# A change to a kernel

A Trainium2 kernel in raw Bass. Each change is traced through the code before it is run; then its result is given, and at the end why.

## The inputs

From the reference program:

~~~python
D_MODEL = 1024
BATCH = 1
SEQ = 512
DEPTH = 1
DEC_BATCH = 8
DEC_SEQ = 16
PAST_LEN = 512
CHUNK = 64
N_MEM = 256
EPS = 1e-6
GDN_HEADS = 4
GDN_DK = 128
GDN_DV = 128
GDN_CONV = 4
GDN_QK = GDN_HEADS * GDN_DK
GDN_V = GDN_HEADS * GDN_DV
GDN_CONV_DIM = 2 * GDN_QK + GDN_V
SC_DIM = 256
SC_GROUPS = 4
SC_CONV = 3
SB_HEADS = 4
SB_DH = 64
SB_W = SB_HEADS * SB_DH
SB_BLOCK = 128
D_MIX = GDN_V + SC_DIM + SB_W
IN_SIZES = (GDN_QK, GDN_QK, GDN_V, GDN_V, GDN_HEADS, GDN_HEADS,
            SC_DIM, SC_DIM, SC_DIM, SB_W, SB_W, SB_W)
D_IN = 2 * GDN_QK + 2 * GDN_V + 2 * GDN_HEADS + 3 * SC_DIM + 3 * SB_W
MEM_HEADS = 4
MEM_DH = 128
MEM_W = MEM_HEADS * MEM_DH
D_FF = 2816
FFN_CONV = 3
kernel_name = "hybrid_streaming_encoder_step"
F32 = jnp.float32
~~~

The reference program's inputs, by name, type and shape:

~~~text
x_prompt: float32 [1, 512, 1024]
x_sample: float32 [8, 16, 1024]
mem_prompt: float32 [1, 256, 1024]
state_gdn: float32 [1, 8, 4, 128, 128]
cache_gdn_conv: float32 [1, 8, 3, 1536]
cache_sc_conv: float32 [1, 8, 2, 256]
cache_sb_k: float32 [1, 8, 512, 4, 64]
cache_sb_v: float32 [1, 8, 512, 4, 64]
cache_mem_k: float32 [1, 8, 256, 4, 128]
cache_mem_v: float32 [1, 8, 256, 4, 128]
cache_ffn_conv: float32 [1, 8, 2, 2816]
norm_mix_g: float32 [1, 1024]
w_in: float32 [1, 1024, 3592]
gdn_conv_w: float32 [1, 4, 1536]
gdn_A_log: float32 [1, 4]
gdn_dt_bias: float32 [1, 4]
gdn_norm_g: float32 [1, 128]
sc_conv_w: float32 [1, 3, 256]
sc_norm_g: float32 [1, 256]
sb_norm_g: float32 [1, 256]
w_mix_out: float32 [1, 1024, 1024]
norm_mem_g: float32 [1, 1024]
mem_in_norm_g: float32 [1, 1024]
w_mq: float32 [1, 1024, 512]
w_mk: float32 [1, 1024, 512]
w_mv: float32 [1, 1024, 512]
mq_norm_g: float32 [1, 128]
mk_norm_g: float32 [1, 128]
w_mo: float32 [1, 512, 1024]
norm_ffn_g: float32 [1, 1024]
w_gate: float32 [1, 1024, 2816]
w_up: float32 [1, 1024, 2816]
ffn_conv_w: float32 [1, 3, 2816]
w_down: float32 [1, 2816, 1024]
~~~

## The kernel

This version passes the check below. Parts that the changes do not touch are left out, as marked.

~~~python
# ... lines 1 to 6 stand in the diff
ACT = mybir.ActivationFunctionType
AX = mybir.AxisListType
P = 128
D_MODEL, SEQ, DEC_BATCH, DEC_SEQ, PAST_LEN = 1024, 512, 8, 16, 512
KD = D_MODEL // P
TOK = SEQ + DEC_BATCH * DEC_SEQ
PT = SEQ // P
NT = TOK // P
HALF = TOK // 2
N_MEM, EPS = 256, 1e-6
HEADS, DK = 4, 128
GDN_DIM = 3 * HEADS * DK
SC_DIM, SB_W, SB_DH = 256, 256, 64
D_IN = 3592
D_FF = 2816
FT = D_FF // P
GAB = 2048
# ... lines 24 to 29 stand in the diff
BLOCK = 64
LM_RING = 10
X_PARTS = 4
SAMPLE_LEVELS = 4
LANE_SIZES = (("w8", 64), ("cacheT", 288), ("cacheS", 32), ("gmk", 128), ("gcw", 48), ("scw", 6), ("gout", 8), ("gmq", 1),
              ("dtb", 4), ("alog", 4))
# ... lines 36 to 41 left out
EARLY = 1152
# ... lines 43 to 48 left out
CQ = R3 + 16 * TOK * 4
KT = CQ + 2 * TOK * 4
YB = KT + 2 * TOK * 4
TILE = 2048
# ... lines 53 to 55 left out
def hybrid_step(nc, A, O):
    ctx = ExitStack()
    with ctx:
        at_r5 = [R5]
        def at(name, shape, offset, dt=F32):
            return nc.alloc_sbuf_tensor_at(name, shape, dt, offset=offset)
        def keep(name, shape, dt=F32):
            n = 4
            for s in shape[1:]:
                n *= s
            t = at(name, shape, at_r5[0], dt)
            at_r5[0] += (n + 31) // 32 * 32
            return t
        def sem(name):
            return ctx.enter_context(nc.semaphore(name))
        def spread(ap, axis, shape):
            return ap.unsqueeze(axis).to_broadcast(shape)
# ... lines 73 to 76 left out
        scr = [at(f"scr{n}", [P, HEADS, P], R0 + 2048 * n) for n in range(10)]
# ... lines 78 to 98 left out
        mkraw = [at(f"mkraw{n}", [P, 2, 512], R1 + 12288 + 4096 * n if n < 7 else EARLY) for n in range(DEC_BATCH)]
        kmT = [at(f"kmT{n}", [P, HEADS, N_MEM], EARLY + 4096 * n if n < 3 else R5 + 3328 + 4096 * (n - 3) if n < 5
# ... lines 101 to 103 left out
        smp_vn, smp_o = [at(f"smp{n}", [P, HEADS, P], R1 + TILE * (4 + n)) for n in range(2)]
        rsrc = [[at(f"rsrc{n}{m}", [P, HEADS, P], CQ + TILE * (2 * n + m)) for m in range(2)] for n in range(2)]
        sqG = [at(f"sqG{n}", [P, TOK], CQ + TOK * 4 * n) for n in range(2)]
# ... lines 107 to 114 stand in the diff
        wraw = [at(f"wraw{n}", [P, BLK], R2 + BLK * 4 * n) for n in range(3)]
        wlo = [at(f"wlo{n}", [P, BLK], R2 + BLK * 4 * n, F32R) for n in range(3)]
        whi_gate = at("whi_gate", [P, BLK], EARLY + 4096, F32R)
        whi = [at(f"whi{n}", [P, BLK], R2 + BLK * 4 * (3 + n), F32R) for n in range(2)]
        qkvz = at("qkvz", [P, 16, TOK], R3)
# ... lines 120 to 157 left out
        ident = keep("ident", [P, P])
        ones = keep("ones", [P, P])
# ... lines 160 to 167 left out
        own8 = keep("own8", [P, DEC_BATCH])
# ... lines 169 to 171 left out
        epsc = keep("epsc", [P, 1])
        nA = keep("nA", [P, HEADS])
# ... lines 174 to 178 left out
        gmk, gcw, scw = lane("gmk", DK), lane("gcw", 12, 4), lane("scw", 2, 3)
        gout, gmq, dtb, alog = lane("gout", 8), lane("gmq", 1), lane("dtb", HEADS), lane("alog", HEADS)
        stat = keep("stat", [P, 3, 40])
        gains = keep("gains", [P, 2, KD])
        mstat = keep("mstat", [P, 4, NT, HEADS])
        gba = keep("gba", [P, NT, 8])
# ... lines 185 to 191 stand in the diff
        etotS = keep("etotS", [P, HEADS, DEC_BATCH])
        cst = keep("cst", [P, 12, 27])
        scst = keep("scst", [P, 2, 18])
# ... lines 195 to 199 left out
        bank = [ctx.enter_context(nc.psum_tensor(f"bank{b}", [P, 512], F32)) for b in range(8)]
        bank_full = [sem(f"bank_full{b}") for b in range(8)]
        bank_free = [sem(f"bank_free{b}") for b in range(8)]
        w_loaded = [sem(f"w_loaded{n}") for n in range(3)]
# ... lines 204 to 211 stand in the diff
            "max_ready", "prob_ready", *[f"mc_loaded{n}" for n in range(DEC_BATCH)],
            *[f"mv_loaded{n}" for n in range(DEC_BATCH)], "om_hi", "qz_ready", "ffn_conv", "ffn_silu", "ahi_ready",
            "alo_ready", "out_sb", "out_mk", "out_mv", "out_rows", "out_frows", "out_pstate", "out_sstate",
            "out_y", "dve_chain", "act_chain", "pool_chain")}
        def flat(t):
            return t[:, :, :].rearrange("p a b -> p (a b)")
# ... lines 218 to 232 left out
        def tri(i):
            return uptri if i < PT else up16
# ... lines 235 to 239 left out
        use = {}
# ... lines 241 to 245 left out
        def filled(eng, key):
            b, n = use[key]
            eng.wait_ge(bank_full[b], n)
            return b
        def evacuated(eng, key):
            b, n = use[key]
            eng.wait_ge(bank_free[b], n)
# ... lines 253 to 258 left out
        def lo_cut(eng, i):
            mine = sum(on_dve(j) == on_dve(i) for j in range(i + 1))
            eng.wait_ge(s["w_lo_dve" if on_dve(i) else "w_lo_ready"], mine)
        def passed(eng, key):
            kind, what = ends[key]
            if kind == "bank":
                filled(eng, what)
            else:
                eng.wait_ge(s["kstep"], what)
# ... lines 268 to 276 left out
        B_SC, B_SX = [cols(A["w_in"], SCOL + SC_DIM * n) for n in (1, 2)]
        B_QKV = [cols(A["w_in"], 256 * n) for n in range(6)]
        B_Z = [cols(A["w_in"], 256 * n) for n in (6, 7)]
        B_SB = cols(A["w_in"], SCOL)
# ... lines 281 to 293 left out
        NI = 20
        SB_ITEMS = [("p", h, i) for h in (0, 1) for i in range(PT)] + [("s", p, None) for p in range(4)] \
            + [("p", h, i) for h in (2, 3) for i in range(PT)]
        N_S = 2 * PT
        TILES_AT = [list(range(NT)) if l < SAMPLE_LEVELS else list(range(PT)) for l in range(LEVELS)]
        GN = (4, 5, 6, 7, 0, 1, 2, 3)
        UNITS = [(name, i, c, h) for name, i in [("sC", B_SC), ("sx", B_SX)] + [(("qkv", n), b) for n, b in enumerate(B_QKV)]
                 for c in range(2) for h in range(2)]
        EVENTS = NI + DEEP
# ... lines 303 to 308 stand in the diff
        block = ctx.enter_context(nc.Block())
        @block.tensor
        def _(pe):
            T = nc.tensor
            def take(key, long=False, at=None):
                at = "long" if long else at or ring[0]
                b = rings[at][ring_at[at] % len(rings[at])]
                ring_at[at] += 1
                turns[b] += 1
                use[key] = (b, turns[b])
                if turns[b] > 1:
                    pe.wait_ge(bank_free[b], turns[b] - 1)
                return b
            def done(ins, key):
                ins.then_inc(bank_full[use[key][0]], 1)
            def step(ins, key):
                ins.then_inc(s["kstep"], 1)
# ... lines 326 to 344 left out
            def across_half(name, i, h):
# ... lines 346 to 348 left out
                for c in range(2):
                    b = take((name, c, h))
                    for k in range(KD):
                        cs = slice(c * P, (c + 1) * P)
# ... lines 353 to 359 left out
            def unit(name, i, c, h, at="bulk"):
# ... lines 361 to 363 left out
                hs, cs = slice(h * HALF, (h + 1) * HALF), slice(c * P, (c + 1) * P)
# ... lines 365 to 373 left out
            def fill():
                unit(*next(fills), at="few")
# ... lines 376 to 401 left out
            def rows_tiles(name, half, blks, left, ts):
# ... lines 403 to 405 left out
                for i in blks:
# ... lines 407 to 409 left out
                    for b, t in zip(bs, ts):
                        tt = slice(t * P, (t + 1) * P)
# ... lines 412 to 530 left out
            pe.wait_ge(s["w8_ready"], 2)
# ... lines 532 to 539 left out
            def turn_gates():
# ... lines 541 to 543 left out
                for t in range(NT):
                    ins = T.transpose(bank[b][:, 8 * t:8 * t + 8], gT[0:8, t * P:(t + 1) * P], ident[0:8, 0:8])
                done(ins, ("gates", 2))
            def turn_keys():
                for t in range(NT):
                    evacuated(pe, ("ck", 0, t))
                for hp in range(2):
                    for g, ts in enumerate(((0, 1, 2, 3), (4,))):
                        b = take(("kT", hp, g))
# ... lines 553 to 558 stand in the diff
                unit(name, i, c, h)
# ... lines 560 to 565 stand in the diff
                    for hp in range(2):
                        for g in range(2):
# ... lines 568 to 572 left out
                    turn_values(back)
                if valued is not None:
# ... lines 575 to 622 stand in the diff
                        ins = T.matmul(packed(b)[half64(g), h, :], left[half64(g), h, :], right[half64(g), h, :],
                                       start=True, stop=True)
                return ins
            def turn_vk(i):
                tt = slice(i * P, (i + 1) * P)
                for name, f0 in (("Vt", 8), ("Kt", 4)):
                    b = take((name, i))
                    for h in range(HEADS):
                        ins = T.transpose(bank[b][:, h * P:(h + 1) * P], qkvz[:, f0 + h, tt], ident[:, :])
# ... lines 632 to 722 left out
            for i in range(PT):
                tt = slice(i * P, (i + 1) * P)
# ... lines 725 to 781 left out
            def memory_rows(name, blks, part, bs, behind=lambda kk: None):
                lo_cut(pe, blks[part])
                wh, wl = wv(whi, blks[part]), wv(wlo, blks[part])
                for kk in range(4):
                    k = 4 * part + kk
                    for t in range(2):
                        o, tt = bank[bs[t]][:, :], slice(t * P, (t + 1) * P)
# ... lines 789 to 1068 left out
        def _(pool):
            G = nc.gpsimd
            chain = [0]
            def link(ins):
                chain[0] += 1
                ins.then_inc(s["pool_chain"], 1)
                pool.wait_ge(s["pool_chain"], chain[0])
# ... lines 1076 to 1082 left out
            def cut_lo(i):
                pool.wait_ge(s["w_hi_ready"], i + 1)
                G.tensor_tensor(wv(wlo, i), wv(wraw, i), wv(whi, i).bitcast(F32), ALU.subtract)\
                    .then_inc(s["w_lo_ready"], 1)
# ... lines 1087 to 1165 left out
            for h in range(HEADS):
                if h >= 2:
                    filled(pool, ("dSs", h - 2, 1))
                G.tensor_tensor(vmask[h % 2][:, :, :], spread(smp_vn[:, h, :], 1, [P, DEC_BATCH, P]),
                                spread(own8[:, :], 2, [P, DEC_BATCH, P]), ALU.mult).then_inc(s["vm_ready"], 1)
# ... lines 1171 to 1181 left out
        def _(act_e):
# ... lines 1183 to 1185 left out
            def link(ins):
                chain[0] += 1
                ins.then_inc(s["act_chain"], 1)
                e.wait_ge(s["act_chain"], chain[0])
            def cut_hi(i):
                e.wait_ge(w_loaded[i % 3], 16 * (i // 3 + 1))
                if i == B_GU[0][0]:
                    filled(e, ("ms", PT, 1))
                elif i >= 2:
                    passed(e, i - 2)
                V(wv(whi, i), wv(wraw, i), ACT.Copy).then_inc(s["w_hi_ready"], 1)
            def rstd(col, n=1, width=D_MODEL, sem="rstd_ready"):
                link(V(stat[:, 1, col:col + n], stat[:, 0, col:col + n], ACT.Ln, bias=epsc[:, :], scale=1.0 / width))
                V(stat[:, 2, col:col + n], stat[:, 1, col:col + n], ACT.Exp, scale=-0.5).then_inc(s[sem], 1)
            def hi_part(kind, n, dst):
                for g in range(2):
                    b = filled(e, (kind, n, g))
                    V(dst[:, 4 * g:4 * g + 4], quad(b), ACT.Copy).then_inc(s["h_hi_ready"], 1)
# ... lines 1204 to 1207 left out
            V(whi[0][:, BLK // 2:BLK], wraw[0][:, BLK // 2:BLK], ACT.Copy).then_inc(s["w_hi_ready"], 1)
            e.wait_ge(s["gains_loaded"], 16)
            for p in range(X_PARTS):
                e.wait_ge(s[f"x_loaded{p}"], 16)
                for k in (2 * p, 2 * p + 1):
                    V(xhi[:, k, :], xT[:, k, :], ACT.Copy, scale=gains[:, 0, k:k + 1]).then_inc(s["xhi_ready"], 1)
                if p == 3:
                    e.wait_ge(s["sqs_ready"], 2)
                V(sqx[SQX[p]][:, :, :], xT[:, 2 * p:2 * p + 2, :], ACT.Square).then_inc(s["sqx_ready"], 1)
# ... lines 1217 to 1222 left out
            V(rx[:, :], rx[:, :], ACT.Exp, scale=-0.5).then_inc(s["rx_ready"], 1)
            for k in range(KD):
                e.wait_ge(s["hf_ready"], k + 1)
                V(hhi[:, k, :], xT[:, k, :], ACT.Copy).then_inc(s["hhi_ready"], 1)
# ... lines 1227 to 1229 left out
            V(w8hi[:, :, :], w8raw[:, :, :], ACT.Copy).then_inc(s["w8_ready"], 1)
# ... lines 1231 to 1235 left out
            def gate(ct):
                e.wait_ge(s["conv_done"], ct + 3)
                V(cb[ct % 2][:, PAD:PAD + TOK], qkvz[:, ct, :], ACT.Sigmoid).then_inc(s["sig_ready"], 1)
            def conv_half(ct, key, h):
                t = cb[ct % 2]
                b = filled(e, key)
                if h == 0:
                    V(t[:, PAD:PAD + HALF], bank[b][:, 0:HALF], ACT.Copy).then_inc(bank_free[b], 1)
                    return
                V(t[:, PAD + HALF:PAD + SEQ], bank[b][:, 0:SEQ - HALF], ACT.Copy)
                V(conv_s(t)[:, :, PAD:], bank[b][:, SEQ - HALF:HALF].rearrange("p (b t) -> p b t", b=DEC_BATCH),
                  ACT.Copy).then_inc(bank_free[b], 1)
# ... lines 1248 to 1262 stand in the diff
                w = (i + 1) * P if kind == "p" else 640
                if n >= DEEP:
# ... lines 1265 to 1267 left out
                    else:
                        passed(e, ("av", n - DEEP))
                for g, (c0, c1) in enumerate(((640 - w, 640),) if kind == "p" else ((0, 512), (512, 640))):
# ... lines 1271 to 1273 left out
                    V(att_m[n % DEEP][:, c0:c1], z, ACT.Sigmoid, scale=-scale).then_inc(bank_free[b], 1)
            def sb_turned(n):
                nb = SB_ITEMS[n][2] + 1 if SB_ITEMS[n][0] == "p" else 5
                for g in range(at_banks(n)):
                    b = filled(e, ("AT", n, g))
                    w = min(4, nb - 4 * g) * P
                    V(att_t[n % DEEP][:, 512 * g:512 * g + w], bank[b][:, 0:w], ACT.Copy).then_inc(bank_free[b], 1)
            def to_sbuf_half(dst, key, h):
                b = filled(e, key)
                V(dst[:, h * HALF:(h + 1) * HALF], bank[b][:, 0:HALF], ACT.Copy).then_inc(bank_free[b], 1)
            def to_sbuf(dst, keys):
                for h in range(2):
                    to_sbuf_half(dst, keys[h], h)
            b = filled(e, ("rcol", 0))
            V(rcol[:, :], bank[b][:, 0:8 * NT].rearrange("p (t e) -> p t e", e=8)[:, :, 0], ACT.Copy).then_inc(bank_free[b], 1)
            evacuated(e, ("rcol", 0))
            for t in range(NT):
                b = filled(e, ("ck", 0, t))
                V(ckv[:, t, :], bank[b][:, :], ACT.Copy, scale=rcol[:, t:t + 1]).then_inc(bank_free[b], 1)
# ... lines 1293 to 1298 stand in the diff
                        b = filled(e, ("kT", hp, g))
                        V(kT[:, hp, c0:c0 + w], bank[b][:, 0:w], ACT.Copy).then_inc(bank_free[b], 1)
            def to_yc(hp):
                b = filled(e, ("oc", hp))
                V(yc[:, hp, 0:SEQ], bank[b][:, :], ACT.Copy).then_inc(bank_free[b], 1)
            def samples_to_yc():
                b = filled(e, ("oc", 2))
                for h2 in range(2):
                    r = slice(64 * h2, 64 * h2 + 64)
# ... lines 1308 to 1311 left out
            def values_out(n):
# ... lines 1313 to 1316 left out
                V(ovs[x % 2][:, :], bank[b][:, 0:P], ACT.Copy).then_inc(bank_free[b], 1)
            for u, (name, i, c, h) in enumerate(UNITS):
# ... lines 1319 to 1323 left out
                elif name != "sx":
                    if h == 0 and ct < 2:
                        e.wait_ge(s["conv_done"], ct + 1)
                    elif h == 0:
                        e.wait_ge(s["silu_done"], ct - 1)
# ... lines 1329 to 1331 left out
                if u in EVENT_AT:
# ... lines 1333 to 1339 left out
                    if valued == N_S - 1:
                        e.wait_ge(s["conv_done"], 2)
                        to_yc(0)
                    if back == N_S + 3:
# ... lines 1344 to 1406 stand in the diff
            e.preload_act_table_set(LN_EXP)
            for l in range(1, LEVELS - 1):
                for i in TILES_AT[l]:
                    b = filled(e, ("Y", l, i))
                    V(Xb[i][:, :, :], packed(b), ACT.Copy).then_inc(bank_free[b], 1)
                if l == 4:
                    cut_hi(B_OUT[0][0])
            upper, lower = half64(0), half64(1)
            for i in range(PT):
                b = filled(e, ("X", LEVELS - 2, i))
                V(Xb[i][upper, :, :], packed(b)[upper, :, :], ACT.Copy).then_inc(bank_free[b], 1)
            for i in range(PT):
                b = filled(e, ("Y", LEVELS - 1, i))
                V(Xb[i][lower, :, :], packed(b)[lower, :, :], ACT.Copy, scale=-1.0).then_inc(bank_free[b], 1)
# ... lines 1421 to 1432 left out
            def vn_part(i):
                b = filled(e, ("vn", i))
                V((smp_vn if i == PT else scr[8 + i % 2])[:, :, :], quad(b), ACT.Copy).then_inc(bank_free[b], 1)
            def o_part(i):
                b = filled(e, ("o", i) if i < PT else ("oT", 0))
                V(qkvz[:, 0:HEADS, i * P:(i + 1) * P], quad(b), ACT.Copy).then_inc(bank_free[b], 1)
            def group_rms(n):
                if n >= 2:
                    e.wait_ge(s["y_ready"], n - 1)
                for h in range(2):
                    b = filled(e, ("gn", n, h))
                    V(rG[n % 2][:, h * HALF:(h + 1) * HALF], bank[b][:, 0:HALF], ACT.Ln, bias=epsc[:, :],
                      scale=1.0 / (DK if GN[n] < 4 else SB_DH)).then_inc(bank_free[b], 1)
                evacuated(e, ("gn", n, 1))
                V(rG[n % 2][:, :], rG[n % 2][:, :], ACT.Exp, scale=-0.5).then_inc(s["rf_ready"], 1)
            def y_hi(n):
                e.wait_ge(s["y_ready"], n + 1)
                V(mxhi[:, GN[n], :], mixed(GN[n]), ACT.Copy).then_inc(s["yhi_ready"], 1)
# ... lines 1451 to 1453 left out
            for i in range(PT):
# ... lines 1455 to 1461 left out
                elif i == 1:
                    b = filled(e, ("o", PT))
                    V(smp_o[:, :, :], quad(b), ACT.Copy).then_inc(bank_free[b], 1)
# ... lines 1465 to 1497 left out
            for t in range(2):
# ... lines 1499 to 1503 left out
                rstd(17 + 4 * t, HEADS, DK, sem="mk_rstd")
# ... lines 1505 to 1531 left out
            def soft(i):
# ... lines 1533 to 1535 left out
                for h in range(HEADS):
                    b = filled(e, ("ms", i, h // 2)) if h % 2 == 0 else b
                    ins = V(probs[i % 2][:, h, :], bank[b][:, (h % 2) * N_MEM:(h % 2 + 1) * N_MEM], ACT.Exp,
                            bias=mstat[:, 1, i, h:h + 1], scale=mscale, accum_out=mstat[:, 2, i, h:h + 1])
# ... lines 1540 to 1626 left out
        def _(dve):
            V = nc.vector
            chain = [0]
            def link(ins):
                chain[0] += 1
                ins.then_inc(s["dve_chain"], 1)
                dve.wait_ge(s["dve_chain"], chain[0])
            def cut_lo(i):
                dve.wait_ge(s["w_hi_ready"], i + 1)
                V.tensor_tensor(wv(wlo, i), wv(wraw, i), wv(whi, i).bitcast(F32), ALU.subtract)\
                    .then_inc(s["w_lo_dve"], 1)
# ... lines 1638 to 1650 left out
            def hidden_lo(k):
                dve.wait_ge(s["hhi_ready"], k + 1)
                V.tensor_tensor(hlo[:, k, :], xT[:, k, :], hhi[:, k, :].bitcast(F32), ALU.subtract).then_inc(s["hlo_ready"], 1)
            def token_lo(k):
                dve.wait_ge(s["xhi_ready"], k + 1)
                V.scalar_tensor_tensor(out=xlo[:, k, :], in0=xT[:, k, :], scalar=gains[:, 0, k:k + 1],
                                       in1=xhi[:, k, :].bitcast(F32), op0=ALU.mult, op1=ALU.subtract).then_inc(s["xlo_ready"], 1)
# ... lines 1658 to 1670 left out
            dve.wait_ge(s["w_hi_ready"], 1)
            V.tensor_tensor(wlo[0][:, first:BLK], wraw[0][:, first:BLK], whi[0][:, first:BLK].bitcast(F32), ALU.subtract)\
                .then_inc(s["w_lo_dve"], 1)
# ... lines 1674 to 1707 left out
            for h in range(2):
                b = filled(dve, ("gates", h))
                V.tensor_copy(gT[:, h * HALF:(h + 1) * HALF], bank[b][0:8, 0:HALF]).then_inc(bank_free[b], 1)
# ... lines 1711 to 1732 left out
            def gdn_conv(ct):
                t = cb[ct % 2]
                if ct >= 2:
                    dve.wait_ge(s["silu_done"], ct - 1)
# ... lines 1737 to 1739 left out
                conv(t, qkvz[:, ct, :], gcw[:, ct, :], 4, cst[:, ct, :], 3).then_inc(s["conv_done"], 1)
            def silu(ct):
# ... lines 1742 to 1758 stand in the diff
                pads(t, cacheS[:, c, :], 2)
                for h in range(2):
                    evacuated(dve, ("sC", c, h))
                b = filled(dve, keys[0])
                V.tensor_tensor(t[:, PAD:PAD + HALF], bank[b][:, 0:HALF], scC[:, c, 0:HALF], ALU.mult)\
                    .then_inc(bank_free[b], 1)
                b = filled(dve, keys[1])
                V.tensor_tensor(t[:, PAD + HALF:PAD + SEQ], bank[b][:, 0:SEQ - HALF], scC[:, c, HALF:SEQ], ALU.mult)
# ... lines 1767 to 1771 left out
                conv(t, yb[:, c, :], scw[:, c, :], 3, scst[:, c, :], 2).then_inc(s["conv_done"], 1)
            def gate_yb(c, h):
                b = filled(dve, ("sB", c, h))
                hs = slice(h * HALF, (h + 1) * HALF)
                V.tensor_tensor(yb[:, c, hs], yb[:, c, hs], bank[b][:, 0:HALF], ALU.mult).then_inc(bank_free[b], 1)
            def weights(n):
# ... lines 1778 to 1789 left out
                mr = m[:, 640 - w:640][:, ::-1]
                link(V.tensor_tensor_scan(mr, mr, ones[:, 0:1].to_broadcast([P, w]), 1.0, ALU.mult, ALU.mult))
# ... lines 1792 to 1808 stand in the diff
                    cut_lo(i + 1)
# ... lines 1810 to 1815 stand in the diff
                    gdn_conv(ct)
                if u in EVENT_AT and EVENT_AT[u] < NI:
# ... lines 1818 to 1848 stand in the diff
            for i in range(NT):
                tt = slice(i * P, (i + 1) * P)
                if i + 1 < NT:
                    decay_part(i + 1)
                dve.wait_ge(s["small_exp"], i + 1)
                V.tensor_tensor(bege[:, i, :], bege[:, i, :], beta[:, i, :], ALU.mult)
                dve.wait_ge(s["dtu_ready"], i + 1)
                d = scr[8 + i % 2][:, :, :]
                b = filled(dve, ("qk", i))
# ... lines 1858 to 1874 stand in the diff
            def vk_part(i):
                b = filled(dve, ("Vt", i))
                slots = (smp_v, smp_kb, smp_kd) if i == PT else (scr[i % 2], scr[2 + i % 2], scr[4 + i % 2])
                if 2 <= i < PT:
                    filled(dve, ("dS", i - 2))
                V.tensor_tensor(slots[0][:, :, :], quad(b), spread(beta[:, i, :], 2, [P, HEADS, P]), ALU.mult)\
# ... lines 1881 to 1886 left out
            def turn_blocks(i):
                V.transpose(flat(Xb[i]), flat(XTb[i])).then_inc(s["xb_ready"], 1)
# ... lines 1889 to 1891 left out
            for l in range(1, LEVELS - 1):
                if l == 1:
                    gate_yb(1, 0)
                for i in TILES_AT[l]:
                    b = filled(dve, ("dX", l, i))
                    if l < last_level(i):
                        V.tensor_tensor(XTb[i][:, :, :], XTb[i][:, :, :], packed(b), ALU.subtract).then_inc(bank_free[b], 1)
# ... lines 1899 to 1970 left out
            def add_res(name, half, t):
                b = filled(dve, (name, half, t))
                c = slice(512 * half, 512 * half + 512)
                V.tensor_tensor(xres[:, t, c], xres[:, t, c], bank[b][:, :], ALU.add).then_inc(bank_free[b], 1)
# ... lines 1975 to 2176 left out
def kernel(**inputs):
# ... lines 2178 to 2184 left out
    for name, a in given.items():
        arrays[f"in_{name}"] = _np.ascontiguousarray(a)
        A[name] = nc.dram_tensor(f"in_{name}", a.shape, F32, kind="ExternalInput").ap()
# ... lines 2188 to 2197 left out
~~~

## The check

Each version is built for the chip and then run in the instruction-level simulator with its race detector on. The run must end, and the outputs must be finite and agree with the reference within bounds. A version can fail by a data race, a semaphore race, a deadlock, NaN or inf, wrong values, a read of memory that it has not written, or a refusal by the build. The simulator fills memory that was never written with NaN and refuses most reads of bytes that still belong to an earlier tile. The race detector takes semaphore waits and drains, with what follows from them, as order. Queue order serves between TensorE's matmuls and transposes, except in the row-tile case below; on another engine it does not order a compute instruction's write after an earlier compute instruction's read, whatever the distance. It also counts as data races, when nothing orders them, two engines on one PSUM bank and 32-partition quadrant, reads included; two matmuls from different row tiles of one tiling mode into one bank and quadrant; and two Pool instructions in which different Q7 cores both read or both write the same 16 partitions, the cores being counted from each operand's start partition. A wait on an engine's compute instruction covers its earlier compute instructions. Most reads of SBUF or PSUM bytes last written under another tensor's name are refused, padding included.

## Change 1, to the kernel above

~~~diff
--- before.py
+++ after.py
@@ -1,6 +1,7 @@
 import concourse.bass as bass
 from concourse import mybir
 from contextlib import ExitStack
+import math
 F32 = mybir.dt.float32
 F32R = mybir.dt.float32r
 ALU = mybir.AluOpType
@@ -24,6 +25,7 @@
 SCOL = GAB + 2 * HEADS
 CKCOL = SCOL + 3 * SC_DIM + SB_W
 PAD = 3
+RMAX = 14.0
 RING = 6
 BLK = 2048
 LEVELS = 7
@@ -107,8 +109,7 @@
         rG = [at(f"rG{n}", [P, TOK], KT + TOK * 4 * n) for n in range(2)]
         mxhi = at("mxhi", [P, KD, TOK], R3 + 4 * TOK * 4, F32R)
         mxlo = at("mxlo", [P, KD, TOK], R1, F32R)
-        sqA = [at(f"sqA{n}", [P, TOK], EARLY + 2560 * n) for n in range(2)]
-        rA = [at(f"rA{n}", [P, TOK], EARLY + 5120 + 2560 * n) for n in range(2)]
+        sqA = [at(f"sqA{n}", [P, TOK], EARLY + 2560 * n) for n in range(4)]
         gT = at("gT", [8, TOK], YB)
         sqM = [at(f"sqM{n}", [P, TOK], R3 + 30720 + 2560 * n) for n in range(2)]
         rM = [at(f"rM{n}", [P, TOK], R3 + 35840 + 2560 * n) for n in range(2)]
@@ -185,7 +186,10 @@
         beta = keep("beta", [P, NT, HEADS])
         gdec = keep("gdec", [P, NT, HEADS])
         gtmp = keep("gtmp", [P, 4, NT, HEADS])
-        gcs = keep("gcs", [P, NT, 3, HEADS])
+        gcs = keep("gcs", [P, NT, 4, HEADS])
+        lnr = keep("lnr", [P, NT, 8])
+        ratio = keep("ratio", [P, NT, HEADS])
+        gown = keep("gown", [P, HEADS, DEC_BATCH])
         kdec = keep("kdec", [P, NT, HEADS])
         bege = keep("bege", [P, NT, HEADS])
         etot = keep("etot", [P, NT, HEADS])
@@ -204,8 +208,8 @@
         s = {n: sem(n) for n in (
             "eps_ready", "ident_ready", "consts", "small_loaded", "gains_loaded", *[f"x_loaded{n}" for n in range(X_PARTS)], "ones_ready", "xhi_ready", "xlo_ready", "sqx_ready", "sqs_ready", "rx_ready",
             "hf_ready", "hhi_ready", "hlo_ready", "mrow_loaded", "memT_loaded", "mem_hi", "mem_lo", "mk_rstd", "pz_ready", "rstd_ready", "xn_ready", "h_hi_ready",
-            "w_hi_ready", "w_lo_ready", "w_lo_dve", "w8_ready", "kstep", "conv_done", "sig_ready", "silu_done", "sq_ready", "rinv_ready",
-            "l2_done", "gates", "gates_act", "rhs_ready", "dif_ready", "dt_ready", "dtu_ready", "small_exp",
+            "w_hi_ready", "w_lo_ready", "w_lo_dve", "w8_ready", "kstep", "conv_done", "sig_ready", "silu_done", "sq_ready", "sq_summed",
+            "l2_ready", "ratio_act", "ratio_ready", "decay_row", "decay_src", "beta_src", "gates", "gates_act", "dif_ready", "dt_ready", "dtu_ready", "small_exp",
             "lt_ready", "xt0_ready", "xb_ready", "xt_zero", "lb_ready", "lm_ready", "kd_ready", *[f"vc_loaded{n}" for n in range(DEC_BATCH)],
             *[f"kc_loaded{n}" for n in range(DEC_BATCH)], "yb_ready", "apart_zero", "apart_ready", "A_ready", "q_blocks", "past_ready", "st_loaded", "vm_ready", "sqf_ready", "rf_ready", "y_ready",
             "yhi_ready", "ylo_ready", "xres_loaded", "gm_loaded", "f_loaded", "qsq_ready", "qr_ready", "qm_ready",
@@ -303,6 +307,8 @@
         FIRST_EVENT = 3
         EVENT_AT = {FIRST_EVENT + e * (len(UNITS) - 1 - FIRST_EVENT) // (EVENTS - 1): e for e in range(EVENTS)}
         assert len(EVENT_AT) == EVENTS
+        SQUARE_AT = {u: c for c, u in enumerate((22, 23, 24, 25, 27, 28, 29, 30))}
+        SUMS_AT = {26: (0, 1, 2, 3), 31: (4, 5, 6, 7)}
         FILL = [(("z", n), b, c, h) for n, b in enumerate(B_Z) for c in range(2) for h in range(2)] \
             + [("sB", B_SB, c, h) for c in range(2) for h in range(2)]
         LM_ORDER = [(l, i) for l in range(1, LEVELS - 1) for i in TILES_AT[l]]
@@ -553,6 +559,19 @@
                         for j, t in enumerate(ts):
                             ins = T.transpose(bank[b][:, j * P:(j + 1) * P], ckv[:, t, hp * P:(hp + 1) * P], ident[:, :])
                         done(ins, ("kT", hp, g))
+            def square_sums(cs):
+                if cs[0] == 0:
+                    take(("l2", 0), long=True)
+                b = use[("l2", 0)][0]
+                for c in cs:
+                    pe.wait_ge(s["sq_ready"], c + 1)
+                    for t in range(NT):
+                        ins = T.matmul(bank[b][:, 8 * t + c:8 * t + c + 1], sqA[c % 4][:, t * P:(t + 1) * P], ones[:, 0:1],
+                                       start=True, stop=True)
+                if cs[-1] == 7:
+                    done(ins, ("l2", 0))
+                else:
+                    ins.then_inc(s["sq_summed"], 1)
             pe.wait_ge(s["consts"], 1)
             ring[0] = "woven"
             for u, (name, i, c, h) in enumerate(UNITS):
@@ -560,6 +579,8 @@
                 if u == 1:
                     turn_gates()
                     turn_keys()
+                if u in SUMS_AT:
+                    square_sums(SUMS_AT[u])
                 if u not in EVENT_AT:
                     continue
                 if EVENT_AT[u] == 0:
@@ -575,48 +596,46 @@
                     values(valued)
                 if scored is not None:
                     scores(scored)
-            def squares(c):
-                pe.wait_ge(s["sq_ready"], c + 1)
-                for h in range(2):
-                    b = take(("l2", c, h))
-                    done(T.matmul(bank[b][:, 0:HALF], ones[:, :], sqA[c % 2][:, h * HALF:(h + 1) * HALF],
-                                  start=True, stop=True), ("l2", c, h))
             ring[0] = "gdn"
-            for c in range(8):
-                if c % 2 == 0:
-                    fill()
-                squares(c)
-            pe.wait_ge(s["gates"], 1)
             def decay_rows(i):
                 b = take(("gcol", i))
                 T.matmul(bank[b][:, 0:4], (uptri if i < PT else up16)[:, :], gdec[:, i, :], start=True, stop=True)
+                if i == PT:
+                    T.matmul(bank[b][:, 8:8 + HEADS * DEC_BATCH], ones[:, :], flat(gown), start=True, stop=True)
                 done(T.matmul(bank[b][:, 4:8], (ones if i < PT else same16)[:, :], gdec[:, i, :],
                               start=True, stop=True), ("gcol", i))
-                pe.wait_ge(s["rhs_ready"], 2 * i + 1)
+                pe.wait_ge(s["decay_src"], i + 1)
                 b = take(("grow", i))
                 done(T.matmul(bank[b][:, :], ones[:, :], flat(rsrc[i % 2][0]), start=True, stop=True), ("grow", i))
-            decay_rows(0)
-            for i in range(NT):
+            def key_products(i):
                 tt = slice(i * P, (i + 1) * P)
-                fill()
-                if i + 1 < NT:
-                    decay_rows(i + 1)
-                if i == 0:
-                    pe.wait_ge(s["l2_done"], 8)
-                b = take(("kk", i))
-                for h in range(HEADS):
-                    ins = T.matmul(bank[b][:, h * P:(h + 1) * P], qkvz[:, 4 + h, tt], qkvz[:, 4 + h, tt],
-                                   start=True, stop=True)
-                done(ins, ("kk", i))
-                b = take(("qk", i))
-                for h in range(HEADS):
-                    ins = T.matmul(bank[b][:, h * P:(h + 1) * P], qkvz[:, 4 + h, tt], qkvz[:, h, tt],
-                                   start=True, stop=True)
-                done(ins, ("qk", i))
-                pe.wait_ge(s["rhs_ready"], 2 * i + 2)
+                for name, f0 in (("kk", 4), ("qk", 0)):
+                    b = take((name, i))
+                    for h in range(HEADS):
+                        ins = T.matmul(bank[b][:, h * P:(h + 1) * P], qkvz[:, 4 + h, tt], qkvz[:, f0 + h, tt],
+                                       start=True, stop=True)
+                    done(ins, (name, i))
+            def beta_rows(i):
+                pe.wait_ge(s["beta_src"], i + 1)
                 b = take(("brow", i))
                 done(T.matmul(bank[b][:, :], ones[:, :], flat(rsrc[i % 2][1]), start=True, stop=True), ("brow", i))
             fill()
+            fill()
+            pe.wait_ge(s["silu_done"], 8)
+            key_products(0)
+            fill()
+            pe.wait_ge(s["gates"], 1)
+            decay_rows(0)
+            beta_rows(0)
+            fill()
+            for i in range(1, NT):
+                decay_rows(i)
+                key_products(i)
+                beta_rows(i)
+                fill()
+            fill()
+            fill()
+            pe.wait_ge(s["silu_done"], 12)
             def by_block(b, left, right):
                 for h in range(HEADS):
                     for g in range(2):
@@ -1248,15 +1267,13 @@
             def to_conv(ct, keys):
                 conv_half(ct, keys[0], 0)
                 conv_half(ct, keys[1], 1)
-            def l2(c):
-                for h in range(2):
-                    b = filled(e, ("l2", c, h))
-                    if c >= 2 and h == 0:
-                        e.wait_ge(s["l2_done"], c - 1)
-                    ins = V(rA[c % 2][:, h * HALF:(h + 1) * HALF], bank[b][:, 0:HALF], ACT.Ln, bias=epsc[:, :])
-                    ins.then_inc(bank_free[b], 1)
-                evacuated(e, ("l2", c, 1))
-                V(rA[c % 2][:, :], rA[c % 2][:, :], ACT.Exp, scale=-0.5).then_inc(s["rinv_ready"], 1)
+            def square(c):
+                if c == 0:
+                    passed(e, ("av", N_S + 3))
+                e.wait_ge(s["silu_done"], c + 1)
+                if c >= 4:
+                    e.wait_ge(s["sq_summed"], 1)
+                V(sqA[c % 4][:, :], qkvz[:, c, :], ACT.Square).then_inc(s["sq_ready"], 1)
             scale = SB_DH ** -0.5
             def sb_in(n):
                 kind, x, i = SB_ITEMS[n]
@@ -1293,6 +1310,9 @@
             cut_hi(B_SC)
             for c in range(2):
                 to_sbuf(cq[:, c, :], [(("cq", 0), c, h) for h in range(2)])
+            def z_out(f):
+                n, c, h = f // 4, f // 2 % 2, f % 2
+                to_sbuf_half(qkvz[:, 12 + 2 * n + c, :], (("z", n), c, h), h)
             def keys_out():
                 for hp in range(2):
                     for g, (c0, w) in enumerate(((0, SEQ), (SEQ, P))):
@@ -1344,63 +1364,73 @@
                         samples_to_yc()
                 if h == 1 and ct >= 1:
                     gate(ct - 1)
+                if u in SQUARE_AT:
+                    square(SQUARE_AT[u])
+            z_out(0)
             gate(11)
             to_yc(1)
             e.preload_act_table_set(LN_EXP)
-            def row_sources(i):
+            def decay_source(i):
+                if i >= 2:
+                    filled(e, ("grow", i - 2))
+                for h in range(HEADS):
+                    ins = V(rsrc[i % 2][0][:, h, :], tri(i)[:, :], ACT.Copy, scale=gdec[:, i, h:h + 1])
+                ins.then_inc(s["decay_row"], 1)
+            def beta_source(i):
                 if i >= 2:
                     filled(e, ("brow", i - 2))
                 for h in range(HEADS):
-                    ins = V(rsrc[i % 2][0][:, h, :], tri(i)[:, :], ACT.Copy, scale=gdec[:, i, h:h + 1])
-                ins.then_inc(s["rhs_ready"], 1)
-                for h in range(HEADS):
-                    ins = V(rsrc[i % 2][1][:, h, :], ident[:, :], ACT.Copy, scale=beta[:, i, h:h + 1])
-                ins.then_inc(s["rhs_ready"], 1)
-            def z_out(f):
-                n, c, h = f // 4, f // 2 % 2, f % 2
-                to_sbuf_half(qkvz[:, 12 + 2 * n + c, :], (("z", n), c, h), h)
-            z_out(0)
-            for c in range(8):
-                l2(c)
-                if c == 3:
-                    cut_hi(B_Z[1])
-                if c % 2 and c < 7:
-                    z_out((c + 1) // 2)
-                if c == 5:
-                    e.wait_ge(s["gates"], 1)
-                    filled(e, ("z", NI - 1, 0))
-                    row_sources(0)
-                if c == 1:
-                    evacuated(e, ("gates", 2))
-                    e.wait_ge(s["gates_act"], 1)
-                    V(gtmp[:, 0], gba[:, :, 0:4], ACT.Exp, scale=-1.0)
-                    link(V(gtmp[:, 1], gtmp[:, 3], ACT.Abs))
-                    link(V(gtmp[:, 1], gtmp[:, 1], ACT.Exp, scale=-1.0))
-                    V(gtmp[:, 1], gtmp[:, 1], ACT.Ln, bias=ones[:, 0:1])
-                    V(nA[:, :], alog[:, :], ACT.Exp).then_inc(s["gates_act"], 1)
-            cut_hi(B_SB)
+                    ins = V(rsrc[i % 2][1][:, h, :], ident[:, :], ACT.Copy, scale=ratio[:, i, h:h + 1])
+                ins.then_inc(s["beta_src"], 1)
+            evacuated(e, ("gates", 2))
+            e.wait_ge(s["gates_act"], 1)
+            V(gtmp[:, 0], gba[:, :, 0:4], ACT.Exp, scale=-1.0)
+            link(V(gtmp[:, 1], gtmp[:, 3], ACT.Abs))
+            link(V(gtmp[:, 1], gtmp[:, 1], ACT.Exp, scale=-1.0))
+            V(gtmp[:, 1], gtmp[:, 1], ACT.Ln, bias=ones[:, 0:1])
+            V(nA[:, :], alog[:, :], ACT.Exp).then_inc(s["gates_act"], 1)
+            b = filled(e, ("l2", 0))
+            V(flat(lnr), bank[b][:, 0:8 * NT], ACT.Ln, bias=epsc[:, :]).then_inc(bank_free[b], 1)
+            e.wait_ge(s["gates"], 1)
+            filled(e, ("z", NI - 1, 0))
+            decay_source(0)
+            e.wait_ge(s["l2_ready"], 1)
+            V(ratio[:, :, :], ratio[:, :, :], ACT.Exp, scale=-0.5).then_inc(s["ratio_act"], 1)
+            cut_hi(B_Z[1])
+            decay_source(1)
+            z_out(1)
+            e.wait_ge(s["ratio_ready"], 1)
+            beta_source(0)
+            beta_source(1)
             def blocks_out(i):
                 e.wait_ge(s["lt_ready"], i + 1)
                 for g in range(2):
                     ins = V(LTb[i][half64(g), :, :], LT[i][half64(g), :, half64(g)], ACT.Copy)
                 ins.then_inc(s["lb_ready"], 1)
-            row_sources(1)
             for i in range(NT):
-                e.wait_ge(s["dif_ready"], 2 * i + 1)
+                evacuated(e, ("gcol", i))
                 V(kdec[:, i, :], gcs[:, i, 2, :], ACT.Exp)
-                V(bege[:, i, :], gcs[:, i, 0, :], ACT.Exp).then_inc(s["small_exp"], 1)
-                e.wait_ge(s["dif_ready"], 2 * i + 2)
+                V(bege[:, i, :], gcs[:, i, 3, :], ACT.Exp)
+                if i < PT:
+                    ins = V(etot[:, i, :], gcs[:, i, 1, :], ACT.Exp)
+                else:
+                    ins = V(etotS[:, :, :], etotS[:, :, :], ACT.Exp)
+                ins.then_inc(s["small_exp"], 1)
+                e.wait_ge(s["dif_ready"], i + 1)
                 V(scr[4 + i % 2][:, :, :], scr[4 + i % 2][:, :, :], ACT.Exp).then_inc(s["dt_ready"], 1)
                 if i >= 2:
                     e.wait_ge(s["lt_ready"], i - 1)
                 b = filled(e, ("grow", i))
                 V(scr[6 + i % 2][:, :, :], quad(b), ACT.Exp).then_inc(bank_free[b], 1)
                 if i + 2 < NT:
-                    row_sources(i + 2)
-                if i < 4:
-                    z_out(4 + i)
+                    decay_source(i + 2)
+                    beta_source(i + 2)
+                z_out(2 + i)
+                if i == 1:
+                    cut_hi(B_SB)
                 if i >= 1:
                     blocks_out(i - 1)
+            z_out(2 + NT)
             blocks_out(PT)
             for j in range(4):
                 V(qkvz[:, 12 + j, :], qkvz[:, 12 + j, :], ACT.Silu)
@@ -1742,17 +1772,6 @@
                 dve.wait_ge(s["sig_ready"], ct + 1)
                 V.tensor_tensor(qkvz[:, ct, :], qkvz[:, ct, :], cb[ct % 2][:, PAD:PAD + TOK], ALU.mult)\
                     .then_inc(s["silu_done"], 1)
-            def square(c):
-                if c < 2:
-                    passed(dve, ("av", N_S + 3))
-                    dve.wait_ge(s["silu_done"], c + 1)
-                if c >= 2:
-                    filled(dve, ("l2", c - 2, 1))
-                V.tensor_tensor(sqA[c % 2][:, :], qkvz[:, c, :], qkvz[:, c, :], ALU.mult).then_inc(s["sq_ready"], 1)
-            def unit_norm(c):
-                dve.wait_ge(s["rinv_ready"], c + 1)
-                V.scalar_tensor_tensor(out=qkvz[:, c, :], in0=qkvz[:, c, :], scalar=DK ** -0.5 if c < 4 else 1.0,
-                                       in1=rA[c % 2][:, :], op0=ALU.mult, op1=ALU.mult).then_inc(s["l2_done"], 1)
             def short_conv(c):
                 keys = [("sx", c, h) for h in range(2)]
                 t = cb[c]
@@ -1792,17 +1811,27 @@
                 V.tensor_tensor(a[:, 640 - w:640], a[:, 640 - w:640], m[:, 641 - w:641], ALU.mult)\
                     .then_inc(s["A_ready"], 1)
             def beta_decay():
-                evacuated(dve, ("gates", 2))
-                V.tensor_tensor(gtmp[:, 3], gba[:, :, 4:8], spread(dtb[:, :], 1, [P, NT, HEADS]), ALU.add)\
-                    .then_inc(s["gates_act"], 1)
                 dve.wait_ge(s["gates_act"], 2)
                 link(V.tensor_scalar(gtmp[:, 0], gtmp[:, 0], 1.0, None, ALU.add))
                 V.reciprocal(beta[:, :, :], gtmp[:, 0])
                 link(V.tensor_scalar(gtmp[:, 2], gtmp[:, 3], 0.0, None, ALU.max))
                 link(V.tensor_tensor(gtmp[:, 2], gtmp[:, 2], gtmp[:, 1], ALU.add))
-                V.scalar_tensor_tensor(out=gdec[:, :, :], in0=gtmp[:, 2], scalar=-1.0,
-                                       in1=spread(nA[:, :], 1, [P, NT, HEADS]), op0=ALU.mult, op1=ALU.mult)\
-                    .then_inc(s["gates"], 1)
+                link(V.scalar_tensor_tensor(out=gdec[:, :, :], in0=gtmp[:, 2], scalar=-1.0,
+                                            in1=spread(nA[:, :], 1, [P, NT, HEADS]), op0=ALU.mult, op1=ALU.mult))
+                V.tensor_tensor(gown[:, :, :], spread(gdec[:, PT, :], 2, [P, HEADS, DEC_BATCH]),
+                                spread(own8[:, :], 1, [P, HEADS, DEC_BATCH]), ALU.mult).then_inc(s["gates"], 1)
+            def log_norms():
+                evacuated(dve, ("l2", 0))
+                link(V.tensor_tensor(ratio[:, :, :], lnr[:, :, 4:8], lnr[:, :, 0:4], ALU.subtract))
+                V.tensor_scalar(lnr[:, :, 0:4], lnr[:, :, 0:4], -0.5, -0.5 * math.log(DK), ALU.mult, ALU.add)
+                V.tensor_scalar(lnr[:, :, 4:8], lnr[:, :, 4:8], -0.5, None, ALU.mult).then_inc(s["l2_ready"], 1)
+            def query_norm(i):
+                dve.wait_ge(s["decay_row"], i + 1)
+                dve.wait_ge(s["l2_ready"], 1)
+                for h in range(HEADS):
+                    ins = V.scalar_tensor_tensor(out=rsrc[i % 2][0][:, h, :], in0=ident[:, :], scalar=lnr[:, i, h:h + 1],
+                                                 in1=rsrc[i % 2][0][:, h, :], op0=ALU.mult, op1=ALU.add)
+                ins.then_inc(s["decay_src"], 1)
             for u, (name, i, c, h) in enumerate(UNITS):
                 ct = (u - 8) // 2
                 if c == 0 and h == 0:
@@ -1810,6 +1839,9 @@
                 if u == 1:
                     b = filled(dve, ("gates", 2))
                     V.tensor_copy(flat(gba), bank[b][:, 0:8 * NT]).then_inc(bank_free[b], 1)
+                    evacuated(dve, ("gates", 2))
+                    V.tensor_tensor(gtmp[:, 3], gba[:, :, 4:8], spread(dtb[:, :], 1, [P, NT, HEADS]), ALU.add)\
+                        .then_inc(s["gates_act"], 1)
                 if h == 1 and name == "sx":
                     short_conv(c)
                 elif h == 1 and ct >= 0:
@@ -1818,31 +1850,32 @@
                     weights(EVENT_AT[u])
                 if h == 1 and ct >= 1:
                     silu(ct - 1)
-                if u == len(UNITS) - 2:
-                    square(0)
-                    square(1)
             silu(11)
-            for c in range(8):
-                if c == 5:
-                    cut_lo(B_Z[1])
-                unit_norm(c)
-                if c + 2 < 8:
-                    square(c + 2)
-                if c == 1:
-                    beta_decay()
-            dve.wait_ge(s["l2_done"], 8)
+            beta_decay()
+            log_norms()
+            query_norm(0)
+            dve.wait_ge(s["ratio_act"], 1)
+            V.scalar_tensor_tensor(out=ratio[:, :, :], in0=ratio[:, :, :], scalar=DK ** 0.5, in1=beta[:, :, :],
+                                   op0=ALU.mult, op1=ALU.mult).then_inc(s["ratio_ready"], 1)
+            cut_lo(B_Z[1])
+            query_norm(1)
             dve.wait_ge(s["out_sb"], 64)
             passed(dve, ("av", NI - 1))
             def decay_part(i):
                 b = filled(dve, ("gcol", i))
-                V.tensor_copy(gcs[:, i, 0:2, :].rearrange("p a h -> p (a h)"), bank[b][:, 0:8]).then_inc(bank_free[b], 1)
-                evacuated(dve, ("gcol", i))
-                V.tensor_tensor(gcs[:, i, 2, :], gcs[:, i, 1, :], gcs[:, i, 0, :], ALU.subtract).then_inc(s["dif_ready"], 1)
+                link(V.tensor_tensor(gcs[:, i, 0, :], bank[b][:, 0:4], lnr[:, i, 4:8], ALU.subtract))
+                V.tensor_tensor(gcs[:, i, 3, :], bank[b][:, 0:4], lnr[:, i, 4:8], ALU.add)
+                V.tensor_tensor(gcs[:, i, 2, :], bank[b][:, 4:8], gcs[:, i, 0, :], ALU.subtract)
+                if i < PT:
+                    ins = V.tensor_copy(gcs[:, i, 1, :], bank[b][:, 4:8])
+                else:
+                    ins = V.tensor_copy(flat(etotS), bank[b][:, 8:8 + HEADS * DEC_BATCH])
+                ins.then_inc(bank_free[b], 1)
                 b = filled(dve, ("grow", i))
                 if i >= 2:
                     dve.wait_ge(s["dtu_ready"], i - 1)
                 for h in range(HEADS):
-                    ins = V.tensor_scalar(scr[4 + i % 2][:, h, :], bank[b][:, h * P:(h + 1) * P], gcs[:, i, 0, h:h + 1], 0.0,
+                    ins = V.tensor_scalar(scr[4 + i % 2][:, h, :], bank[b][:, h * P:(h + 1) * P], gcs[:, i, 0, h:h + 1], RMAX,
                                           ALU.subtract, ALU.min)
                 ins.then_inc(s["dif_ready"], 1)
             decay_part(0)
@@ -1858,17 +1891,15 @@
                 V.tensor_tensor(qkD[i][:, :, :], quad(b), d, ALU.mult).then_inc(bank_free[b], 1)
                 b = filled(dve, ("kk", i))
                 V.tensor_tensor(LT[i][:, :, :], quad(b), d, ALU.mult).then_inc(bank_free[b], 1)
+                if i + 2 < NT:
+                    query_norm(i + 2)
                 evacuated(dve, ("kk", i))
                 b = filled(dve, ("brow", i))
                 V.tensor_tensor(LT[i][:, :, :], LT[i][:, :, :], quad(b), ALU.mult).then_inc(bank_free[b], 1)
                 evacuated(dve, ("grow", i))
                 er = scr[6 + i % 2]
-                if i < PT:
-                    V.tensor_copy(etot[:, i, :], er[:, :, P - 1])
-                else:
-                    V.tensor_copy(etotS[:, :, :], er[:, :, :].rearrange("p h (b t) -> p h b t", b=DEC_BATCH)[:, :, :, DEC_SEQ - 1])
                 V.tensor_tensor(qkvz[:, 0:HEADS, tt], qkvz[:, 0:HEADS, tt], er[:, :, :], ALU.mult).then_inc(s["lt_ready"], 1)
-                if i == 0:
+                if i == 2:
                     cut_lo(B_SB)
             gate_yb(0, 0)
             gate_yb(0, 1)
~~~

### Trace

1. Hunks in order.
- `import math`, `RMAX = 14.0`: names only.
- `sqA` grows from two to four buffers over EARLY..EARLY+10240; `rA` (its upper half) goes.
- `gcs` gets a fourth row; `lnr`, `ratio`, `gown` are new persistent tensors.
- Semaphores `rinv_ready`, `l2_done`, `rhs_ready` go; `sq_summed`, `l2_ready`, `ratio_act`, `ratio_ready`, `decay_row`, `decay_src`, `beta_src` come.
- `SQUARE_AT`, `SUMS_AT`: squares are woven into the 32 units.
- PE: `square_sums` into one "long" bank; then `decay_rows`, `key_products`, `beta_rows`, with fills reordered.
- ACT: `square`, `z_out` moved, `decay_source`/`beta_source`, the `Ln` of the sums, exponents of `gcs` rows 2 and 3, `etot`.
- DVE: `square` and `unit_norm` removed; `log_norms`, `query_norm`, new `decay_part`, `gtmp[:, 3]` moved to u = 1.

2. Algebra. Queries and keys are no longer normalised in `qkvz`. With S = sum of squares + eps, `lnr[0:4]` becomes lq = -0.5 ln Sq - 0.5 ln 128, and `lnr[4:8]` becomes lk = -0.5 ln Sk. `grow` column j sums `tri*gdec` plus `ident*lq`, giving G_j + lq_j. `gcs` row 0 is G_p - lk_p. The difference is G_j - G_p + lq_j + lk_p, so `qkD` carries both norms and DK^-0.5. For `kk`, `ratio` = beta * sqrt(128) * exp(-0.5(ln Sk - ln Sq)) replaces the query norm by the key norm. Row 2 is total - G + lk (`kdec`), row 3 is G + lk (`bege`). `er` = exp(G + lq) normalises the query. All agree with the old products.

3. Does `min` with 14 clip a valid entry or overflow? eps 1e-6 bounds lk by 6.91 and lq by 4.48, total 11.39, and decay only lowers it. exp(14) is about 1.2e6, finite, for entries to be masked. The mask between `dt_ready` and `dtu_ready` is left out; a zero multiplier kills a finite value.

4. Sums layout. `bank[b][:, 8 * t + c:8 * t + c + 1]` gets lhsT `sqA` [128,128] and rhs `ones[:, 0:1]`: one column per (t, c), matching `flat(lnr)` of [5, 8]. Each has `start=True`; the Trainium skill's PSUM page says a first matmul clears bits but not data, so packed columns survive as none accumulates.

5. Square timing. ACT squares c = 0..3 at u = 22..25 and 4..7 at u = 27..30. `square(0)` needs `silu_done` 1 (DVE u = 11), `square(3)` 4 (u = 17), `square(7)` 8 (u = 25). PE at u = 26 needs `sq_ready` 4, set by ACT at u = 25; `square(4)` needs `sq_summed` 1, from PE at u = 26; PE at u = 31 needs 8, from u = 30. No later unit is awaited. Item 11's `av` falls at u = 22, in the same unit as ACT's wait.

6. Are the bytes at EARLY+5120..10240 free then? They used to be written as `rA` after the units; now `square(2)` writes at u = 24. The ACT wait `passed(e, ("av", N_S + 3))` orders all later squares behind the last sample item. Earlier owners there are left out, so no fault is shown.

7. "long" bank. The `l2` take comes after `oc` 0, 2 and 1. With two long banks, it lands on that of `oc` 2, freed by `samples_to_yc` before u = 26. The ring list is left out.

8. Gate chain. DVE at u = 1 incs `gates_act` to 1 after `evacuated(dve, ("gates", 2))`; ACT waits 1 and raises it to 2; `beta_decay` waits 2. `gdec` is linked before `gown` reads it; `gown` incs `gates`. PE reads `gown` after `pe.wait_ge(s["gates"], 1)`. 4*8 = 32 columns at 8..39 match `flat(etotS)`.

9. `log_norms`: `evacuated(dve, ("l2", 0))` follows ACT's `Ln`. The ratio subtraction is linked before `lnr` is overwritten. `l2_ready` covers both scalings; ACT's `ratio` exponent waits it, DVE waits `ratio_act`, ACT's `beta_source` waits `ratio_ready`. Every writer is ordered.

10. `rsrc` reuse. For i = 2, `decay_source` waits `filled` on `grow` 0, `beta_source` on `brow` 0. `query_norm(2)` in DVE trip 0 waits `decay_row` 3, set in ACT trip 0 after `dif_ready` 1 and `grow` 0. PE then meets `decay_src` 3. Trip 2 gives index 4, the last. No circle.

11. `decay_part`: row 0 is linked before row 2 reads it, and each op has one PSUM input. `bank_free` sits on the final copy; ACT's `evacuated(e, ("gcol", i))` covers the rows. `etotS` is exponentiated in place after that, and DVE's later wait on `small_exp` orders its readers. `bege` follows the same wait.

12. `key_products` waits `silu_done` 8, and the value transposes wait 12, replacing what `l2_done` implied. DVE overwrites queries only after `filled` on ("qk", i). The missing `l2_done` wait on DVE is replaced by the chain silu_done → square → sums → `Ln` → `evacuated`.

13. Fills. PE: 2 + 1 + 1 + 4 + 2 = 10, formerly 4 + 5 + 1 = 10. `z_out`: 0, 1, 2..6, 7, eight in all. Even one "few" bank works: fill 3 follows `brow` 0, and `z_out(2)` needs only `grow` 0 and `brow` 0. `cut_hi(B_SB)` at i = 1 needs fill 3, issued before `decay_rows(1)`.

14. Ring "gdn". New order: kk0, qk0, gcol0, grow0, brow0, gcol1, grow1. DVE frees kk0 only after `decay_part(1)`, which needs grow1. grow1 is the seventh take, so six banks would put it on kk0's bank and stop everything; seven or more do not. `RING = 6` is printed, but the list of `rings["gdn"]` is left out, so the size is not known. Later trips: grow(n) at distance six meets gcol(n-1), already freed.

15. `z_out(0)` now precedes `to_yc(1)` on ACT. If the first "few" bank were that of `oc` 1, fill 0 would wait for `to_yc(1)` while ACT waits for fill 0. Again the list is not printed; no line shows the overlap.

16. Moved read: `dtb` at u = 1 on DVE. It is a lane beside `w8`, and the gates it follows were computed from `w8`. The load itself is left out, but nothing printed splits the lanes.

17. Weighing. Algebra, semaphore counts and same-engine hazards close. The riskiest access is grow1's bank in step 14, resting on the unseen ring size; next are the `sqA` upper half, closed by `passed(e, ("av", N_S + 3))`, and `z_out(0)`'s order. No printed line proves a fault, so a pass is forecast, with a hang as the main alternative.

Verdict before the run: it passes the check (chance of passing: 58 in 100).

### Result

The version deadlocked.

~~~text
DeadlockException: Deadlock detected!
simulate(): machine quiescent with 59 timeline(s) still parked — deadlock:
  core 0 I-1933: parked on SemWait { wait: SyncWait { sync_type: semaphore, id: 110, ant_name: Some("bank_free2"), wait_mode: sem_ge_imm, wait_value: Some(13), wait_reg: None }, receive_overhead_ns: 29 }
  core 0 I-7243: parked on SemWait { wait: SyncWait { sync_type: semaphore, id: 101, ant_name: Some("bank_full1"), wait_mode: sem_ge_imm, wait_value: Some(17), wait_reg: None }, receive_overhead_ns: 0 }
  core 0 I-7583: parked on SemWait { wait: SyncWait { sync_type: semaphore, id: 165, ant_name: Some("dt_ready"), wait_mode: sem_ge_imm, wait_value: Some(2), wait_reg: None }, receive_overhead_ns: 35 }
[cut]
~~~

## Trying a fix

Step 14 found it, likely with six banks in the gdn ring: TensorE is parked on `bank_free2` 13 because `grow` 1 takes `kk` 0's bank. Pool's `dt_ready` 2 hangs on it, as likely does the weight load's wait for `bank_full1` 17.

~~~diff
--- before.py
+++ after.py
@@ -627,8 +627,10 @@
             pe.wait_ge(s["gates"], 1)
             decay_rows(0)
+            decay_rows(1)
             beta_rows(0)
             fill()
             for i in range(1, NT):
-                decay_rows(i)
+                if i + 1 < NT:
+                    decay_rows(i + 1)
                 key_products(i)
                 beta_rows(i)
~~~

`grow` 1 becomes the sixth take, and `brow` 0 the seventh; VectorE frees `kk` 0 before it waits for `brow` 0. Later takes meet banks freed by work already issued, and `query_norm(i + 1)` runs in trip i - 1, so no circle forms. Early key products and the ten fills stay. A ring of five would still hang, and a race or wrong value hidden by the hang could show. Chance of passing: 72 in 100.

The patched version failed with a data race.

~~~text
RaceCondition: Single-core race (core 0)
READ(qkvz_179) without proper synchronization with prior op WRITE(qkvz_179) which is Activation instruction #283, but this READ is only synchronized with Activation instructions through #282.
Prior Instruction I-8237 : ACT Activation wait:S[bank_full0]>=17 out=[dt.float32@qkvz_179_set+9600:[[10240, 128], [1, 320]]] in=[dt.float32@bank0_set:[[512, 128], [1, 320]], 0, 1, 0] func=ActivationFunctionType.Copy  update:S[bank_free0]++1
Current Instruction I-8249 : ACT Activation out=[dt.float32@qkvz_179_set+9600:[[10240, 128], [1, 640]]] in=[dt.float32@qkvz_179_set+9600:[[10240, 128], [1, 640]], 0, 1, 0] func=ActivationFunctionType.Silu 
~~~

### A second try, on top of the first

The first fault is gone: the run gets past the gate section, and a race that the hang hid now shows. Both instructions are on ScalarE. The row is 16 * 640 elements, so offset 9600 is `qkvz` column 15, and I-8237 writes its first 320: f = 6, `z_out(2 + i)` at i = 4. I-8249 is the `Silu` of j = 3. Between them only `blocks_out` waits, on `lt_ready`, which reaches back to ScalarE's `grow` 4 exponent, #282; `z_out(6)` is #283. The change moved the last copies from `z_out(4 + i)` at i = 3 to trip 4 and to `z_out(2 + NT)`, f = 7, which writes the other half equally unwaited. A wait on the bank freed by f = 7, placed before the `Silu` loop, covers both halves.

~~~diff
--- before.py
+++ after.py
@@ -1435,4 +1435,5 @@
             z_out(2 + NT)
             blocks_out(PT)
+            evacuated(e, (("z", 1), 1, 1))
             for j in range(4):
                 V(qkvz[:, 12 + j, :], qkvz[:, 12 + j, :], ACT.Silu)
~~~

f = 7 has the key `(("z", 1), 1, 1)`, and its copy increments the awaited `bank_free`; the wait covers f = 6 as an earlier ScalarE instruction. A later turn of that bank is freed only after this increment, so the count stays safe. ScalarE waits only for its own earlier work, so no circle arises. The risk is another moved access, such as `etot` or `etotS`, whose later readers are not printed. Chance of passing: 77 in 100.

The patched version passed the check.

The patched version passed in the simulator and was not run on a chip. The first patch's six banks, Pool as waiter and the weight load as waiter were guesses at left-out lines. The second cause says "Between them only `blocks_out` waits": `z_out(2 + NT)` also waits, in `filled`, for its own bank, which does not cover `z_out(6)`. It also places both moved copies at i = 3 before the change; f = 7 was there, but f = 6 was at i = 2. The patch cures both faults. `brow` 0 now stands behind `decay_rows(1)`, and early `key_products(0)` stays.

## Why change 1 failed

Two rules decide the case. From the code: `take` waits for the bank's previous turn, so an item must not reuse a bank that its consumer frees only after awaiting that item. DVE's trip 0 runs `decay_part(i + 1)` before it frees the `qk` and `kk` banks. The kernel before the change was safe because its loop issued `decay_rows(i + 1)` ahead of the key products. The same semaphore cycle would hang a chip.

From the check: queue order on ScalarE does not make an earlier write visible to a later read; a wait or an explicit drain has to cover it. Before the change the last `z_out` came in trip 3, so trip 4's work and `blocks_out(PT)` stood behind it: `lt_ready` 5 follows ScalarE's `grow` 4 exponent, which follows every `z_out`. Moving two copies behind that exponent took the cover away.

The trace in hindsight. Step 14 found the cycle, then set it aside with "the size is not known". Fewer than seven banks could not pass: six stop at `grow` 1, five at `gcol` 1, four at `brow` 0. The printed code has eight banks, and "long" and "few" rings besides, so seven for "gdn" would leave one bank for both unless rings overlap. The runs now fit six alone: seven would not have stopped there, and five would have stopped the patched version at `grow` 1. The original order was a further sign that the change had removed a protection.

Step 13 counted the eight `z_out` calls but did not follow the last two to the `Silu` loop that reads them, and step 17's claim that same-engine hazards close is wrong for that reason. Its "No printed line proves a fault" is wrong too: the lines that decide the second fault are printed in the diff. Step 15's suspicion about `z_out(0)` and `to_yc(1)` is not the fault: the patched version keeps that order and passes.

To carry over. When a change reorders takes from a PSUM bank ring, compare each bank's hold with the consumer's order: count the takes between an item and everything its consumer awaits before freeing it, and test that count against every ring size the eight banks allow. When it moves a write later, look for a wait between that write and its next reader, on the same engine too.
